# A change to a kernel

A Trainium2 kernel in raw Bass. Each change is traced through the code before it is run; then its result is given, and at the end why.

## The inputs

From the reference program:

~~~python
D_MODEL = 1024
BATCH = 1
SEQ = 256
DEPTH = 1
DEC_BATCH = 8
DEC_SEQ = 1
PAST_LEN = 1024
PAGE_SIZE = 128
SSM_EXPAND = 2
D_INNER = SSM_EXPAND * D_MODEL
SSM_HEAD_DIM = 64
SSM_HEADS = D_INNER // SSM_HEAD_DIM
SSM_GROUPS = 4
SSM_HEADS_PER_GROUP = SSM_HEADS // SSM_GROUPS
D_STATE = 128
CONV_WIDTH = 4
CONV_DIM = D_INNER + 2 * SSM_GROUPS * D_STATE
SSD_CHUNK = 128
ATTN_HEAD_DIM = 64
HEADS_PER_DIL_GROUP = 4
DIL_GROUPS = ((128, 1), (512, 4), (2048, 16))
N_ATTN_HEADS = HEADS_PER_DIL_GROUP * len(DIL_GROUPS)
ATTN_WIDTH = N_ATTN_HEADS * ATTN_HEAD_DIM
ATTN_OUT_WIDTH = HEADS_PER_DIL_GROUP * ATTN_HEAD_DIM
PROJ_SIZES = (D_INNER, CONV_DIM, SSM_HEADS, ATTN_WIDTH, ATTN_WIDTH, ATTN_WIDTH, D_MODEL, D_MODEL)
D_IN_PROJ = D_INNER + CONV_DIM + SSM_HEADS + 3 * ATTN_WIDTH + 2 * D_MODEL
N_EXPERTS = 32
TOP_K = 4
D_FF = D_MODEL
SWIGLU_LIMIT = 7.0
SWIGLU_ALPHA = 1.702
MOE_BLOCK = 128
ALPHA = (2.0 * DEPTH) ** 0.25
BETA = (8.0 * DEPTH) ** -0.25
~~~

The reference program's inputs, by name, type and shape:

~~~text
x_prompt: float32 [1, 256, 1024]
x_sample: float32 [8, 1, 1024]
state_ssm: float32 [1, 8, 32, 64, 128]
state_conv: float32 [1, 8, 3, 3072]
cache_kv_w128: float32 [1, 8, 128, 2, 4, 64]
cache_kv_w512: float32 [1, 8, 512, 2, 4, 64]
cache_kv_w2048: float32 [1, 8, 2048, 2, 4, 64]
w_in: float32 [1, 1024, 9504]
conv_w: float32 [1, 4, 3072]
conv_b: float32 [1, 3072]
dt_bias: float32 [1, 32]
a_log: float32 [1, 32]
d_skip: float32 [1, 32]
ssm_norm_g: float32 [1, 2048]
w_out_ssm: float32 [1, 2048, 1024]
w_out_attn: float32 [1, 256, 1024]
w_out: float32 [1, 1024, 1024]
ln1_g: float32 [1, 1024]
ln1_b: float32 [1, 1024]
w_router: float32 [1, 1024, 32]
b_router: float32 [1, 32]
w_gate_up: float32 [1, 32, 1024, 2048]
b_gate_up: float32 [1, 32, 2048]
w_down: float32 [1, 32, 1024, 1024]
b_down: float32 [1, 32, 1024]
ln2_g: float32 [1, 1024]
ln2_b: float32 [1, 1024]
~~~

## The kernel

This version passes the check below. Parts that the changes do not touch are left out, as marked.

~~~python
from contextlib import ExitStack
import numpy as np
import concourse.bass as bass
from concourse import mybir
F32 = mybir.dt.float32
F32R = mybir.dt.float32r
I32 = mybir.dt.int32
U32 = mybir.dt.uint32
ALU = mybir.AluOpType
ACT = mybir.ActivationFunctionType
X = mybir.AxisListType.X
P = 128
D = 1024
KT = D // P
TP, TS = 256, 8
T = TP + TS
INNER, HEADS, HP, NST, GROUPS = 2048, 32, 64, 128, 4
HPG = HEADS // GROUPS
# ... lines 19 to 39 left out
CH = 2048
RING = 5
# ... lines 42 to 52 left out
def bc(ap, shape):
    return ap.broadcast_to(shape)
def build(nc, x_prompt, x_sample, state_ssm, state_conv, cache_kv_w128, cache_kv_w512, cache_kv_w2048, w_in,
# ... lines 56 to 64 left out
    def S(name):
        if name not in sems:
            sems[name] = keep.enter_context(nc.semaphore(name))
        return sems[name]
    class Chain:
        def __init__(self, eng, name):
            self.eng, self.sem, self.n = eng, S(name), 0
        def then(self, ins):
            self.n = self.n + 1
            ins.then_inc(self.sem, 1)
            self.eng.wait_ge(self.sem, self.n)
    with keep:
# ... lines 77 to 102 left out
        with ExitStack() as raw:
            wraw = sb(raw, "wraw", [P, RING, CH])
        with ExitStack() as raw:
            wlow = sb(raw, "wlow", [P, RING, CH], F32R)
        wnat = sb(keep, "wnat", [P, RING, CH])
# ... lines 108 to 120 left out
        SM, XB = 0, 912
        QK = XB + XT * T
        ZA = QK + QT * T
        SA = ZA + ZT * T
# ... lines 125 to 127 left out
        acum = place(SM, "acum", [HEADS, 2, P])
        hcol = place(SM + 256, "hcol", [HEADS, 8])
        dtok = place(SM + 264, "dtok", [P, 6, HEADS])
        feat = place(SM + 456, "feat", [P, 32])
        head4 = place(SM + 488, "head4", [HEADS, HEADS, 4])
        gn = place(SM + 864, "gn", [P, ZT])
        dec1 = place(SM + 880, "dec1", [P, HEADS])
# ... lines 135 to 144 left out
        wdt = place(QK + 1024, "wdt", [P, KT, HEADS])
        wdt_h = place(QK + 1280, "wdt_h", [P, KT, HEADS], F32R)
        wdt_l = place(QK + 1536, "wdt_l", [P, KT, HEADS], F32R)
# ... lines 148 to 150 left out
        dts = place(SA + 3072, "dts", [HEADS, 8, T])
# ... lines 152 to 154 left out
        acb = place(SA, "acb", [P, 3, HPG, P])
# ... lines 156 to 159 left out
        ctile = place(SA + 5632, "ctile", [P, HPG, P])
# ... lines 161 to 195 left out
        selfo = place(SM, "selfo", [TS, NH * DH])
        mix_hi = place(SA + 2176, "mix_hi", [P, 4, D], F32R)
        gates_hi = place(SA + 6272, "gates_hi", [P, KT // 2, TP], F32R)
        gates_lo = place(SA + (KT // 2) * T, "gates_lo", [P, KT // 2, T], F32R)
        keys_of = (keys01[:, 0], keys01[:, 1], keys2[:, :, :])
        vsel = (vsel0[:, :, :], vsel1[:, :, :], vsel2[:, :, :])
        own_rows = ident[:, :].rearrange("p (q r) -> p q r", r=QW)
        wmx = place(XX, "wmx", [P, 2, CH])
        wmh = place(XX + 2 * CH, "wmh", [P, 4, CH])
        lns = place(XX + 6 * CH, "lns", [QW + TS, 2, 512])
        bdn = place(XX + 6 * CH, "bdn", [P, D])[BLK:BLK + NE, :]
        moe = ExitStack()
        xres = sb(moe, "xres", [P, 3, D])
        lnp = sb(moe, "lnp", [P, 2, D])
        fifth_a = sb(moe, "fifth_a", [P, CH])
        sb(moe, "moe_gap", [P, QK - 6144 - D])
        x1 = sb(moe, "x1", [P, 3, D])
        lg = sb(moe, "lg", [P, 3, NE])
        wr = sb(moe, "wr", [P, KT, NE])
        br = sb(moe, "br", [P, NE])
        lncol = sb(moe, "lncol", [P, KT])
        bw = sb(moe, "bw", [P, NE])
        mx = sb(moe, "mx", [P, 3, 8])
        ix = sb(moe, "ix", [P, 3, 8], U32)
        ixf = sb(moe, "ixf", [P, 3, 8])
        gate = sb(moe, "gate", [P, 3, TOPK])
        gsum = sb(moe, "gsum", [P, 3])
        with ExitStack() as behind:
            hu = sb(behind, "hu", [P, 2, KT * QW])
        with ExitStack() as behind:
            ysamp = sb(behind, "ysamp", [QW + TS, 512])
        pick = sb(moe, "pick", [P, 3, TOPK, NE])
        pick2 = sb(moe, "pick2", [P, 3, TOPK, NE])
        mask = sb(moe, "mask", [P, 3, NE])
        gm = sb(moe, "gm", [P, 3, NE])
        fifth_b = sb(moe, "fifth_b", [P, CH])
        gmT = sb(moe, "gmT", [P, T])[BLK:BLK + NE, :]
        strict = sb(moe, "strict", [P, P])
        ecol = sb(moe, "ecol", [P, NE])
        with ExitStack() as behind:
            gtok = sb(behind, "gtok", [P, TP])
        limits = sb(moe, "limits", [P, TOPK, NE])
        above = sb(moe, "above", [P, TOPK, NE])
        spare64 = sb(moe, "spare64", [P, NE])
        first64 = sb(moe, "first64", [P, NE])
        fold = sb(moe, "fold", [P, NE])
        lpart = sb(moe, "lpart", [P, T])
        cnt = sb(moe, "cnt", [P, 4, NE])
        slot = sb(moe, "slot", [P, 3, NE])
        sl = sb(moe, "sl", [P, 3])
        sl0 = sb(moe, "sl0", [P, 3, 2])
        blkbase = sb(moe, "blkbase", [P, 1])
        ovc = sb(moe, "ovc", [1, MAX_OV, NE])
        tabf = sb(moe, "tabf", [1, MAX_BLK + 5])
        tab = sb(moe, "tab", [1, MAX_BLK + 5], I32)
        lnst = sb(moe, "lnst", [P, 3, 16])
        oneh = sb(moe, "oneh", [P, 3, BLK])
        ohg = sb(moe, "ohg", [P, 3, 2, BLK])
        gcol = sb(moe, "gcol", [P, 3])
        xst = sb(moe, "xst", [P, 2, KT, QW])
        bcur = sb(moe, "bcur", [P, 2 * KT])
        gsam = sb(moe, "gsam", [P, BLK])
        orow = sb(moe, "orow", [P, 512])
        sums = sb(moe, "sums", [TS, 8])
        oneh1 = sb(moe, "oneh1", [P, 3, BLK])
        spare = sb(moe, "spare", [P, 3, CH])
        x1T = [xres[:, t, 0:KT * r].rearrange("p (k i) -> p k i", k=KT) for t, r in ((0, P), (1, P), (2, TS))]
        part_cols = (slice(0, P), slice(P + TS, T), slice(P, P + TS))
        moe.close()
        hturn = place(0, "hturn", [P, 2 * 2 * KT * QW])
        hb = place(D, "hb", [P, 2 * 2 * KT * QW])
        orow_last = place(D, "orow_last", [P, 512])
        gtok_last = place(D + 512, "gtok_last", [P, TP])
        gsam_last = place(D + 512 + TP, "gsam_last", [P, BLK])
        sg = place(2 * D, "sg", [P, 2, KT * QW])
        hst = place(2 * D + 512, "hst", [P, KT, 2, QW])
        xst1 = orow.rearrange("p (h k r) -> p h k r", h=2, r=QW)
        hst_last = xst.rearrange("p h k r -> p (h k r)").rearrange("p (k h r) -> p k h r", h=2, r=QW)
        sb(keep, "arena", [P, ARENA])
# ... lines 275 to 288 stand in the diff
            if u < 4:
                return 2 * INNER + 256 * u
            if u < 12:
                return INNER + 256 * (u - 4)
            if u < 20:
                return 256 * (u - 12)
# ... lines 295 to 301 stand in the diff
            return 30 <= m < 58
        def lows_before(m):
            return sum(by_pool(i) == by_pool(m) for i in range(m + 1))
        MIX_ACT = ("w4", "w5", "g4", "w6", "g6", "w7")
        MIX_DVE = ("g4", "g6", "w4", "w5", "w6", "w7")
        def mix_high_ready(eng, what):
            eng.wait_ge(S("high_done"), NT + MIX_ACT.index(what) + 1)
        def mix_low_ready(eng, what):
            eng.wait_ge(S("low_done"), lows_before(NT - 1) + MIX_DVE.index(what) + 1)
        def mix_part(ring, k):
            return ring[:, native_slot(N_SSM + N_ATT + k // 2), (k % 2) * D:(k % 2 + 1) * D]
        def mix_high(k):
            return mix_hi[:, (3, 2, 0, 1)[k - 4], :]
        def moe_slot(m):
            return (whm[:, 0:2, :], wmh[:, 0:2, :], wmh[:, 2:4, :], wmx[:, :, :], None, wnat[:, 0:2, :], wnat[:, 2:4, :],
                    spare[:, 0:2, :], None)[m % PLACES]
        def in_halves(m):
            return m % PLACES in SPLIT_PLACES
        def moe_half(m, a_):
            if m % PLACES == SPLIT_PLACES[0]:
                return (fifth_a, fifth_b)[a_][:, :]
            if m % PLACES == SPLIT_PLACES[1]:
                return (wnat[:, 4, :], spare[:, 2, :])[a_]
            return moe_slot(m)[:, a_, :]
        def moe_sem(m):
            return S(f"moe_in{m % PLACES}")
        def moe_landed(eng, m, rep=0):
            parts = 2 if in_halves(m) else 1
            eng.wait_ge(moe_sem(m), 16 * parts * (m // PLACES + 1) + 16 * parts * rep)
        def first_chunk(b):
            return PAIR * b - 2
        def gate_up_done(eng, b):
            eng.wait_ge(S("chunk_used"), GU_CH if isinstance(b, int) and b == 0 else PAIR * b + 2)
        block = keep.enter_context(nc.Block())
        @block.sync
        def _(sp):
            def load(n, dst, src):
                sp.dma_start(dst, src).then_inc(S(f"raw_landed{n % RING}"), 16)
            def move_cache(n):
                b, part = divmod(n, 6)
                gi, i, of = (2, part, 4) if part < 4 else (5 - part, 0, 1)
                w = DIL[gi][0]
                row = 2 * HG * DH
                words = (w - 1) * row // of
                src = caches[gi][0, b].rearrange("w t h e -> (w t h e)")[row + i * words:row + (i + 1) * words]
                dst = sample_kv[gi][0, b].rearrange("w t h e -> (w t h e)")[i * words:(i + 1) * words]
                sp.dma_start(dst.rearrange("(p c) -> p c", p=P), src.rearrange("(p c) -> p c", p=P)).then_inc(
                    S("copies_out"), 16)
            sp.dma_start(x_tok[:, 0:2, :], x_prompt[0].rearrange("(t p) d -> p t d", p=P)).then_inc(S("x_in"), 16)
            sp.dma_start(x_tok[0:TS, 2, :], x_sample.rearrange("b s d -> (b s) d")).then_inc(S("x_in"), 16)
            pieces = iter(range(6 * TS))
            def decay_in(it):
# ... lines 354 to 361 stand in the diff
                return t.rearrange("f p b -> p f b")
            def by_head(t):
                return t.rearrange("f (s l) b -> (f s) (l b)", l=16)
            def state_in(b):
                if b >= HSN:
                    sp.wait_ge(S("hs_read"), b - HSN + 1)
                    sp.wait_ge(S(f"hs_out{b % HSN}"), 16 * (b // HSN))
                sp.dma_start(hs[:, b % HSN, :, :].rearrange("p l n -> p (l n)"), state_dram(state_ssm, b)).then_inc(S(f"hs_in{b % HSN}"), 16)
            def state_back(b):
                sp.wait_ge(S("hnew_ready"), b + 1)
                sp.dma_start(state_dram(sample_ssm, b), hs[:, b % HSN, :, :].rearrange("p l n -> p (l n)")).then_inc(S(f"hs_out{b % HSN}"), 16)
            for u in range(N_PROJ):
                if u == 2:
                    sp.dma_start(rows[0:CW, :], conv_w[0]).then_inc(S("rows_in"), 16)
                    sp.dma_start(rows[CW:CW + 1, :], conv_b).then_inc(S("rows_in"), 16)
                    sp.dma_start(rows[5:29, :], state_conv[0].rearrange("b j c -> (b j) c")).then_inc(S("rows_in"), 16)
                    sp.dma_start(wdt[:, :, :], w_in_v[:, :, DT_COL:DT_COL + HEADS]).then_inc(S("wdt_in"), 16)
                    sp.dma_start(gn_rows[:, :], ssm_norm_g[0].rearrange("(a b) -> a b", b=P)).then_inc(S("rows_in"), 16)
# ... lines 380 to 391 stand in the diff
                    decay_in((u - 13) // 2)
                if u == 5:
                    of_quarter = b_gate_up[0].rearrange("e (b q n) -> q e b n", b=4, q=NQ)
                    for q in range(NQ):
                        sp.dma_start(bgu_rows[QW * q:QW * q + NE, :, :], of_quarter[q]).then_inc(S("rows_in"), 16)
                if u == 18:
                    sp.wait_ge(S("ctmp_done"), XT // 2)
                    to_prompt = prompt_conv[0, 0].rearrange("j (f q c) -> q j f c", q=NQ, c=QW)
                    to_samples = sample_conv[0, :, 2, :].rearrange("b (f q c) -> q b f c", q=NQ, c=QW)
                    for q in range(NQ):
                        at = QW * q + QW - TS
                        sp.dma_start(to_prompt[q], tail[at - 3:at, :, :]).then_inc(S("conv_out"), 16)
                        sp.dma_start(to_samples[q], tail[at:at + TS, :, :]).then_inc(S("conv_out"), 16)
                    sp.dma_start(sample_conv[0, :, 0:2, :], state_conv[0, :, 1:3, :]).then_inc(S("conv_out"), 16)
                if u in (10, 14):
                    state_in((u - 10) // 4)
                elif u == 17:
                    with nc.allow_non_contiguous_dma(reason="eight tokens"):
                        sp.wait_ge(S("conv_done"), 12)
                        sp.dma_start(by_feature(x_scratch), xbc[:, X0:X0 + ZT, TP:T]).then_inc(S("xs_out"), 16)
                        sp.wait_ge(S("xs_out"), 16)
                        sp.dma_start(xdts[:, :, :].rearrange("p l b -> p (l b)"), by_head(x_scratch)).then_inc(S("xs_in"), 16)
                elif u >= 19 and u % 2:
                    if u < 19 + 2 * TS:
                        state_back((u - 19) // 2)
                    if u == 17 + 2 * TS:
                        with nc.allow_non_contiguous_dma(reason="eight tokens"):
                            sp.wait_ge(S("hs_read"), TS)
                            sp.dma_start(by_head(y_scratch), ysum[:, :, :].rearrange("p l b -> p (l b)")).then_inc(S("ysc_out"), 16)
                            sp.wait_ge(S("ysc_out"), 16)
                            sp.dma_start(ysf[:, :, :], by_feature(y_scratch)).then_inc(S("ysc_in"), 16)
                elif u >= 20 and u < 20 + 2 * (TS - HSN):
                    state_in((u - 16) // 2)
            def native(i):
                if i < RING:
                    sp.wait_ge(S("tile_done"), 2 * (N_PROJ - RING + i) + 2)
                else:
                    sp.wait_ge(S("native_used"), i - RING + 1)
                dst = wnat[:, native_slot(i), :]
                if i < N_SSM:
                    pair, half = divmod(i, 2)
                    dst = dst.rearrange("p (k c) -> p k c", k=KT)
                    src = w_out_ssm[0, half * D:half * D + D, pair * 256:pair * 256 + 256].rearrange("(k p) c -> p k c", p=P)
                elif i == N_SSM:
                    dst = dst.rearrange("p (a c) -> p a c", a=2)
                    src = w_out_attn[0].rearrange("(a p) c -> p a c", p=P)
                else:
                    r = 256 * (i - N_SSM - N_ATT)
                    dst = dst.rearrange("p (a c) -> p a c", a=2)
                    src = w_out[0, r:r + 256, :].rearrange("(a p) c -> p a c", p=P)
                sp.dma_start(dst, src).then_inc(S(f"native_landed{native_slot(i)}"), 16)
            for i in range(RING):
                native(i)
                for _ in range(3):
                    move_cache(next(pieces))
            sp.wait_ge(S("kvtok_ready"), 2)
            sp.wait_ge(S("qkvs_ready"), 2)
            for gi, (w, _) in enumerate(DIL):
                for kv in range(2):
                    f = 6 * kv + 2 * gi
                    if w == P:
                        sp.dma_start(prompt_kv[gi][0, 0, :, kv].rearrange("t h e -> t (h e)"),
                                     kvtok[:, 1, f:f + 2, :].rearrange("p f c -> p (f c)")).then_inc(S("kv_out"), 16)
                    else:
                        sp.dma_start(prompt_kv[gi][0, 0, w - TP:w, kv].rearrange("(t p) h e -> p t (h e)", p=P),
                                     kvtok[:, :, f:f + 2, :].rearrange("p t f c -> p t (f c)")).then_inc(S("kv_out"), 16)
                    sp.dma_start(sample_kv[gi][0, :, w - 1, kv].rearrange("b h e -> b (h e)"),
                                 qkvs[:, 6 + f:8 + f, :].rearrange("b f c -> b (f c)")).then_inc(S("kv_out"), 16)
            for i in range(RING, N_SSM + N_ATT + N_OUT):
                native(i)
                move_cache(next(pieces))
                if i < N_SSM:
                    move_cache(next(pieces))
            def gate_up(m, e, j):
                rows_ = wgu[bass.ds(e, 1), j * 256:(j + 1) * 256, :]
                if in_halves(m):
                    for a_ in range(2):
                        sp.dma_start(moe_half(m, a_), rows_.rearrange("e (p a) n -> p (e a) n", a=2)[:, a_, :]).then_inc(
                            moe_sem(m), 16)
# ... lines 471 to 521 left out
            with sp.If(more):
                with sp.Fori(NE, nblk) as b:
                    e = sp.value_load(tab[0:1, bass.ds(b, 1)], min_val=0, max_val=NE - 1)
                    before = sp.value_load(tab[0:1, bass.ds(b - 1, 1)], min_val=0, max_val=NE - 1)
                    block_chunks(b, first_chunk(FREE_BLOCK), e, before, PAIR)
# ... lines 527 to 544 left out
        def _(pool):
# ... lines 546 to 563 left out
            def c_tile(gi):
                pool.wait_ge(S("cexp_done"), gi + 1)
                ct = xbc[:, C0 + gi, P:2 * P].unsqueeze(1)
                g.tensor_tensor(ctile[:, :, :], ctile[:, :, :], bc(ct, [P, HPG, P]), ALU.mult).then_inc(
                    S("ctile_ready"), 1)
            def low(m):
                if by_pool(m):
                    pool.wait_ge(S("high_done"), m + 1)
                    g.tensor_tensor(half_of(wlow, m), half_of(wraw, m), high_of(m).bitcast(F32),
                                    ALU.subtract).then_inc(S("low_pool"), 1)
            for it in range(2 * GROUPS):
# ... lines 575 to 580 left out
            for gi in range(GROUPS):
# ... lines 582 to 585 left out
                if gi == 1:
                    pool.wait_ge(S("yz_ready"), GROUPS + 1)
# ... lines 588 to 590 left out
            pool.wait_ge(S("pssm_out"), 16 * GROUPS)
            g.iota(sback[:, :], [[-1, P]], base=P, channel_multiplier=0,
                   allow_small_or_imprecise_dtypes=True).then_inc(S("rel_ready"), 1)
            pool.wait_ge(S("ysq_sum"), GROUPS)
# ... lines 595 to 598 left out
            with nc.allow_non_contiguous_dma(reason="one column per partition"):
                g.dma_start(wr[:, :, :], w_router[0].rearrange("(k p) e -> p k e", p=P)).then_inc(S("router_w"), 16)
                g.dma_start(br[:, :], b_router.broadcast_to([P, NE])).then_inc(S("router_w"), 16)
# ... lines 602 to 608 left out
            for gi, (w, _) in enumerate(DIL):
                if w > TP:
                    dst = prompt_kv[gi][0, 0, 0:w - TP].rearrange("(p a) t h e -> p a (t h e)", p=P)
                    g.dma_start(dst, bc(zero[:, :].unsqueeze(1), [P, (w - TP) // P, 512])).then_inc(
# ... lines 613 to 636 left out
                g.tensor_copy(gcol[:, :], gm[:, :, bass.ds(e, 1)].rearrange("p t e -> p (t e)")).then_inc(
                    S("gcol_ready"), 1)
                g.tensor_copy(bcur[:, :], bgu[:, :, bass.ds(e, 1)].rearrange("p f e -> p (f e)")).then_inc(
                    S("bcur_ready"), 1)
            pool.wait_ge(*reached("slot_ready"))
            row_in_block(0, 0)
            row_in_block(1, 1)
            pool.wait_ge(*reached("gm_ready"))
            columns(0)
            pool.wait_ge(*reached("table_ready"))
            nblk = pool.value_load(tab[0:1, MAX_BLK + 3:MAX_BLK + 4], min_val=NE, max_val=MAX_BLK)
            with pool.Fori(1, nblk) as b:
                e = expert_of(b)
                pool.wait_ge(S("ohg_ready"), b)
                pool.wait_ge(S("bias_added"), b)
                columns(e)
                e2 = expert_of(b + 1)
                pool.wait_ge(S("oneh_ready"), b + 1)
                row_in_block(b + 1, e2)
            pool.wait_ge(S("copies_out"), 16 * 6 * TS)
            pool.wait_ge(S("zeros_out"), 32)
        @block.scalar
        def _(act):
            a = nc.scalar
            own = Chain(act, "act_chain")
            for k in range(KT):
                act.wait_ge(S("xT_psum"), k + 1)
                a.activation(xh[:, k, :], bank[(k + 4) % 8][:, 0:T], ACT.Copy).then_inc(S("xh_done"), 1)
            def high(m):
                raw_ready(act, m // 2)
                if m >= HL:
                    act.wait_ge(S("tile_done"), m - HL + 1)
                a.activation(high_of(m), half_of(wraw, m), ACT.Copy).then_inc(S("high_done"), 1)
            raw_ready(act, 0)
            a.activation(high_of(0)[:, 0:4, :], half_of(wraw, 0)[:, 0:4, :], ACT.Copy).then_inc(S("high_done"), 1)
            for m in range(1, HL):
                high(m)
                if m == 1:
                    act.wait_ge(S("wdt_in"), 16)
                    a.activation(wdt_h[:, :, :], wdt[:, :, :], ACT.Copy).then_inc(stage("wdt_high"), 1)
            act.wait_ge(*reached("params_psum"))
            for i in range(2):
                a.activation(cs[:, 12 * i:12 * i + 12, 0:29], bank[i][:, 0:12 * 32].rearrange(
                    "p (f c) -> p f c", c=32)[:, :, 0:29], ACT.Copy).then_inc(S("params_ready"), 1)
            a.activation(gn[:, :], bank[3][:, 0:ZT], ACT.Copy).then_inc(S("params_ready"), 1)
            def slot(m):
                act.wait_ge(S("tile_done"), m + 1)
                out = bank[6 + m % 2][:, 0:T]
                if m < XT:
                    u, k = divmod(m, 2)
                    act.wait_ge(S("params_ready"), 3)
                    if u >= 3:
                        act.wait_ge(S("conv_done"), u - 2)
                    w = cs[:, conv_tile(m), :]
                    a.activation(xbc[:, m, :], out, ACT.Copy)
                    a.activation(ctmp[:, u % 3, k, :], out, ACT.Identity, bias=w[:, 4:5], scale=w[:, 3:4]).then_inc(
                        S("bank_free"), 1)
                elif m < Q_AT:
                    a.activation(zz[:, m - Z_AT, :], out, ACT.Silu).then_inc(S("bank_free"), 1)
                elif m < G_AT:
                    a.activation(qkv[:, m - Q_AT, :], out, ACT.Copy).then_inc(S("bank_free"), 1)
                else:
                    a.activation(gates[:, m - G_AT, :], out, ACT.Sigmoid).then_inc(S("bank_free"), 1)
                if m + HL < NT:
                    high(m + HL)
            def conv_silu(u):
                act.wait_ge(S("ctmp_done"), u + 1)
                a.activation(xbc[:, 2 * u:2 * u + 2, :], ctmp[:, u % 3, :, :], ACT.Silu).then_inc(S("conv_done"), 1)
            for u in range(XT // 2):
                slot(2 * u)
                slot(2 * u + 1)
                if u == 0:
                    act.wait_ge(*reached("dt_abs"))
                    own.then(a.activation(dts[:, 1, :], dts[:, 1, :], ACT.Exp))
                    a.activation(dts[:, 1, :], dts[:, 1, :], ACT.Ln, bias=1.0).then_inc(S("dt_ln"), 1)
                    act.wait_ge(S("cols_in"), 48)
                    a.activation(hcol[:, 2:3], hcol[:, 1:2], ACT.Exp).then_inc(S("dt_ln"), 1)
                if u == 1:
                    act.wait_ge(*reached("acum_ready"))
# ... lines 716 to 722 stand in the diff
                                 ACT.Copy).then_inc(S("dtok_ready"), 1)
                    a.activation(feat[:, :], bank[1][:, 0:32], ACT.Copy).then_inc(S("dtok_ready"), 1)
                    a.activation(dec1[:, :], bank[2][:, 0:HEADS], ACT.Copy).then_inc(S("dtok_ready"), 1)
                if u >= 2:
                    conv_silu(u - 2)
            slot(XT)
            conv_silu(10)
            slot(XT + 1)
            conv_silu(11)
            def ssd_prepare(it):
                gi, c = divmod(it, 2)
                act.wait_ge(S("ssd_prep"), it + 1)
                if it >= 2:
                    act.wait_ge(S("ssd_state"), it - 1)
                a.activation(btok[:, it % 2, :], bank[1][:, 0:P], ACT.Copy).then_inc(S("btok_ready"), 1)
                act.wait_ge(S(f"acb_in{it % 3}"), 16 * (it // 3 + 1))
                lm = acb[:, it % 3, :, :]
                if c == 1:
                    if gi:
                        act.wait_ge(S("ssd_y"), it - 1)
                    a.activation(ctile[:, :, :], lm, ACT.Exp).then_inc(S("cexp_done"), 1)
                    act.wait_ge(S("cexp_done"), gi + 1)
                for h in range(HPG):
                    hh = gi * HPG + h
                    last = a.activation(lm[:, h, :], lm[:, h, :], ACT.Relu, bias=dtok[:, 2 + c, hh:hh + 1], scale=-1.0)
                own.then(last)
                a.activation(lm, lm, ACT.Exp, scale=-1.0).then_inc(S("lexp_done"), 1)
            def first_state(gi):
                act.wait_ge(S("ssd_state"), 2 * gi + 1)
                if gi:
                    act.wait_ge(S("ssd_y"), 2 * gi)
                    act.wait_ge(S("hT_ready"), gi)
                a.activation(s0[:, :], bank[5], ACT.Copy).then_inc(S("s0_ready"), 1)
            def state_out(gi):
                act.wait_ge(S("hturn_psum"), gi + 1)
                a.activation(hT[:, :], bank[5], ACT.Copy).then_inc(S("hout_ready"), 1)
                act.wait_ge(S("hout_ready"), gi + 1)
                act.dma_start(prompt_ssm[0, 0, gi * HPG:(gi + 1) * HPG].rearrange("(i q) p n -> (q p) i n", q=2),
                              hT[:, :].rearrange("p (i n) -> p i n", n=P)).then_inc(S("pssm_out"), 16)
            slot(26)
            act.wait_ge(*reached("bcrow_psum"))
            a.activation(bcrow[:, :], bank[3][:, 0:2 * P], ACT.Copy).then_inc(S("bcrow_ready"), 1)
            ssd_prepare(0)
            for it in range(2 * GROUPS):
                m = 26 + 4 * it
                if it == 3:
                    act.wait_ge(S("conv_out"), 16 * 9)
                    act.wait_ge(S("conv_done"), 12)
                if it:
                    slot(m)
                if it % 2 == 1:
                    first_state(it // 2)
                slot(m + 1)
                if it >= 2 and it % 2 == 0:
                    state_out(it // 2 - 1)
                if it + 1 < 2 * GROUPS:
                    ssd_prepare(it + 1)
                slot(m + 2)
                slot(m + 3)
            act.wait_ge(S("ssd_y"), 2 * GROUPS)
            act.wait_ge(S("ssd_state"), 2 * GROUPS)
            slot(58)
            slot(59)
            def squares(gi):
                act.wait_ge(S("yz_ready"), (3, 3, 4, 5)[gi])
                if gi >= 2:
                    act.wait_ge(S("ss_psum"), gi - 1)
                a.activation(ysq[:, gi % 2, :, :], zz[:, 4 * gi:4 * gi + 4, :], ACT.Square).then_inc(S("ysq_ready"), 1)
            slot(60)
            slot(61)
            state_out(GROUPS - 1)
            slot(62)
            squares(0)
            slot(63)
            squares(1)
            slot(64)
            slot(65)
            squares(2)
# ... lines 801 to 823 left out
            act.wait_ge(S("yz_ready"), GROUPS + 1)
# ... lines 825 to 834 left out
            act.wait_ge(S("pssm_out"), 16 * GROUPS)
# ... lines 836 to 889 left out
            act.dma_start(lnp[:, 0, :], ln1_g.broadcast_to([P, D])).then_inc(S("xres_in"), 16)
            act.dma_start(lnp[:, 1, :], ln1_b.broadcast_to([P, D])).then_inc(S("xres_in"), 16)
# ... lines 892 to 901 left out
            def gates_split(k):
                act.wait_ge(S("merge_done"), k // 2 + 1)
                act.wait_ge(S("branch_b"), KT // 2)
                a.activation(gates_hi[:, k - 4:k - 2, :], gates[:, k:k + 2, 0:TP], ACT.Copy).then_inc(S("high_done"), 1)
# ... lines 906 to 931 left out
            act.dma_start(lnp[:, 0, :], ln2_g.broadcast_to([P, D])).then_inc(S("ln2_in"), 16)
            act.dma_start(lnp[:, 1, :], ln2_b.broadcast_to([P, D])).then_inc(S("ln2_in"), 16)
            for i, row in enumerate((ln2_g, ln2_b)):
                for half, (at, n) in enumerate(((0, QW), (QW, TS))):
                    act.dma_start(lns[at:at + n, i, :], row[:, 512 * half:512 * half + 512].broadcast_to([n, 512])).then_inc(
# ... lines 937 to 951 left out
            def gate_rows(b, at=2, tok=gtok, sam=gsam):
                act.wait_ge(S("gt_done"), b + 1)
                a.activation(tok[:, :], bank[at][:, 0:TP], ACT.Copy)
                a.activation(sam[0:BLK, 0:TS], bank[at][0:BLK, TP:T], ACT.Copy)
                a.activation(sam[BLK:P, QW:QW + TS], bank[at][BLK:P, TP:T], ACT.Copy).then_inc(S("gt_ready"), 1)
# ... lines 957 to 987 left out
        def _(dve):
# ... lines 989 to 994 left out
            def low(m):
# ... lines 996 to 998 left out
                v.tensor_tensor(half_of(wlow, m), half_of(wraw, m), high_of(m).bitcast(F32), ALU.subtract).then_inc(
                    S("low_done"), 1)
            raw_ready(dve, 0)
            own.then(v.tensor_copy(high_of(0)[:, 4:8, :], half_of(wraw, 0)[:, 4:8, :]))
            dve.wait_ge(S("high_done"), 1)
            for ks in (slice(0, 4), slice(4, 8)):
                v.tensor_tensor(half_of(wlow, 0)[:, ks, :], half_of(wraw, 0)[:, ks, :],
# ... lines 1006 to 1016 left out
            own.then(v.tensor_scalar(dts[:, 0, :], bank[4][0:HEADS, 0:T], hcol[:, 0:1], None, ALU.add))
# ... lines 1018 to 1022 left out
            own.then(v.tensor_tensor(stprod[:, :, :, :], cs[:, :, 5:29].rearrange("p f (b j) -> p f b j", j=CW - 1),
                                     bc(cs[:, :, 0:CW - 1].unsqueeze(2), [P, XT, TS, CW - 1]), ALU.mult))
# ... lines 1025 to 1029 left out
            for c in range(2):
                own.then(v.tensor_tensor_scan(acum[:, c, :], ones[0:HEADS, :], dts[:, 3, c * P:(c + 1) * P], 0.0,
                                              ALU.mult, ALU.add))
            for c in range(2):
                last = v.tensor_scalar(dts[:, 4, c * P:(c + 1) * P], acum[:, c, :], acum[:, c, P - 1:P], None,
                                       ALU.subtract)
            last.then_inc(stage("acum_ready"), 1)
            v.tensor_copy(dts[:, 7, 0:8], dts[:, 2, TP:T]).then_inc(S("dt_ready"), 1)
            v.tensor_scalar(dts[:, 6, HEADS:2 * HEADS], ident[0:HEADS, 0:HEADS], hcol[:, 3:4], None, ALU.mult).then_inc(
                S("dt_ready"), 1)
            v.tensor_copy(head4[:, :, :], bc(ident[0:HEADS, 0:HEADS].unsqueeze(2), [HEADS, HEADS, 4])).then_inc(
                S("dt_ready"), 1)
            dve.wait_ge(S("dt_exp"), 3)
            v.tensor_tensor(dts[:, 5, 0:TP], dts[:, 4, 0:TP], dts[:, 2, 0:TP], ALU.mult).then_inc(S("dt_ready"), 1)
            v.tensor_scalar(dts[:, 6, 0:HEADS], ident[0:HEADS, 0:HEADS], hcol[:, 4:5], None, ALU.mult).then_inc(
                S("dt_ready"), 1)
            steps = Chain(dve, "conv_steps")
            def convolve(u):
# ... lines 1048 to 1050 left out
                for m in range(1, CW):
                    for k in range(2):
                        t = ctmp[:, u % 3, k, :]
                        last = v.scalar_tensor_tensor(out=t[:, m:TP], in0=xbc[:, 2 * u + k, 0:TP - m],
                                                      scalar=cs[:, f + k, 3 - m:4 - m], in1=t[:, m:TP], op0=ALU.mult,
# ... lines 1056 to 1058 left out
                t = ctmp[:, u % 3, :, TP:T]
# ... lines 1060 to 1073 left out
            xs_ = xbc[:, X0:X0 + ZT, TP:T]
            v.tensor_tensor(xskip[:, :, :], xs_, bc(feat[:, 16:32].unsqueeze(2), [P, ZT, TS]), ALU.mult)
            def per_head(ap, n):
                return bc(ap.unsqueeze(2), [P, HPG, n])
            def ssd_prepare(it):
                gi, c = divmod(it, 2)
                heads = slice(gi * HPG, (gi + 1) * HPG)
# ... lines 1081 to 1090 left out
            def ssd_scores(it):
                dve.wait_ge(S("cbm_ready"), it + 1)
                dve.wait_ge(S("lexp_done"), it + 1)
                lm = acb[:, it % 3, :, :]
                v.tensor_tensor(lm, lm, bc(cbm[:, it % 2, :].unsqueeze(1), [P, HPG, P]), ALU.mult).then_inc(
# ... lines 1096 to 1108 left out
            def decayed_state(gi):
# ... lines 1110 to 1113 left out
                own.then(v.tensor_tensor(h, s0[:, :].rearrange("p (h e) -> p h e", e=HP),
                                         per_head(dec1[:, gi * HPG:(gi + 1) * HPG], HP), ALU.mult))
            def all_rows(b, at):
                return bc(bank[2 + b % 2][:, at:at + P].unsqueeze(1), [P, ZT, P])
            def new_state(b):
                dve.wait_ge(S("bc_psum"), b + 1)
                if b == 0:
                    dve.wait_ge(S("xs_in"), 16)
                    own.then(v.tensor_tensor(xdts[:, :, :], xdts[:, :, :], bc(feat[:, 0:TS].unsqueeze(1), [P, ZT, TS]),
# ... lines 1123 to 1136 left out
            for it in range(2 * GROUPS):
# ... lines 1138 to 1144 left out
                if it + 1 < 2 * GROUPS:
# ... lines 1146 to 1155 left out
                if it and it + 1 < 2 * GROUPS:
                    ssd_scores(it + 1)
            low(62)
            ssd_finish(2 * GROUPS - 1)
            low(63)
            dve.wait_ge(S("y_done"), 2 * GROUPS)
            dve.wait_ge(S("bank_free"), Q_AT)
            for i in range(ZT // 2):
                if i == 4:
# ... lines 1165 to 1167 left out
                    v.tensor_tensor(zz[:, :, TP:T], zz[:, :, TP:T], xs_, ALU.mult).then_inc(S("yz_ready"), 1)
                if i in (2, 5):
                    low(64 + i // 5)
                z = zz[:, 2 * i:2 * i + 2, 0:TP]
                last = v.tensor_tensor(z, z, xbc[:, X0 + 2 * i:X0 + 2 * i + 2, 0:TP], ALU.mult)
# ... lines 1173 to 1194 left out
            dve.wait_ge(S("ss_psum"), GROUPS)
# ... lines 1196 to 1203 left out
            for gi in range(GROUPS):
# ... lines 1205 to 1302 left out
            v.tensor_tensor(ss[:, :, :], ss[:, :, :], bc(sst[:, 0, :].unsqueeze(2), [TS, NH, P + 1]),
# ... lines 1304 to 1311 left out
            own.then(v.tensor_tensor(ss[:, :, :], ss[:, :, :], bc(sst[:, 7, :].unsqueeze(2), [TS, NH, P + 1]), ALU.mult))
# ... lines 1313 to 1323 left out
            v.tensor_tensor(sown[:, :, :].rearrange("p r (h e) -> p r h e", e=DH),
                            bank[5].rearrange("p (r h e) -> p r h e", r=2, e=DH),
                            bc(own_head[:, :].unsqueeze(1).unsqueeze(3), [P, 2, HG, DH]), ALU.mult).then_inc(
                S("sown_ready"), 1)
            dve.wait_ge(*reached("so_psum"))
            v.tensor_copy(oT[:, :, TP:T], bank[4][:, 0:2 * TS].rearrange("p (f b) -> p f b", b=TS)).then_inc(
# ... lines 1330 to 1350 left out
            def gates_low(k):
                mix_high_ready(dve, f"g{k}")
                v.tensor_tensor(gates_lo[:, k - 4:k - 2, 0:TP], gates[:, k:k + 2, 0:TP],
# ... lines 1354 to 1411 left out
            def chosen(lo, hi):
                n = hi - lo
                own.then(v.tensor_tensor(pick[:, lo:hi, :, :], bc(ecol[:, :].unsqueeze(1).unsqueeze(1), [P, n, TOPK, NE]),
                                         bc(ixf[:, lo:hi, 0:TOPK].unsqueeze(3), [P, n, TOPK, NE]), ALU.is_equal))
# ... lines 1416 to 1424 left out
            def first_one_hot(n, at, lo, hi):
                return v.tensor_tensor(at[:, lo:hi, :], bc(iota64[:, :].unsqueeze(1), [P, hi - lo, BLK]),
# ... lines 1427 to 1456 left out
            def each_tile(ap):
                return bc(ap.unsqueeze(1), [P, 3, NE])
# ... lines 1459 to 1464 left out
            own.then(v.tensor_tensor(above[:, :, :], bc(total.unsqueeze(1), [P, TOPK, NE]), limits[:, :, :], ALU.is_gt))
# ... lines 1466 to 1480 left out
            own.then(v.tensor_tensor(gate[:, :, :], gate[:, :, :], bc(gsum[:, :].unsqueeze(2), [P, 3, TOPK]), ALU.mult))
            own.then(v.tensor_tensor(pick2[:, :, :, :].rearrange("p t j e -> p (t j) e"),
                                     pick[:, :, :, :].rearrange("p t j e -> p (t j) e"),
                                     bc(gate[:, :, :].rearrange("p t j -> p (t j)").unsqueeze(2), [P, 3 * TOPK, NE]),
# ... lines 1485 to 1489 left out
            own.then(v.tensor_tensor(ovc[:, :, :], ovc[:, :, :], bc(incl[0:1, :].unsqueeze(1), [1, MAX_OV, NE]),
# ... lines 1491 to 1501 left out
            def one_hot(n):
                dve.wait_ge(S("sl_ready"), n + 1)
                dve.wait_ge(S("ohg_ready"), n)
                v.tensor_tensor(oneh[:, :, :], bc(iota64[:, :].unsqueeze(1), [P, 3, BLK]),
                                bc(sl[:, :].unsqueeze(2), [P, 3, BLK]), ALU.is_equal).then_inc(S("oneh_ready"), 1)
            def gated(b, at=oneh):
                dve.wait_ge(S("oneh_ready"), b + 1)
                dve.wait_ge(S("gcol_ready"), b + 1)
                v.tensor_tensor(ohg[:, :, :, :], bc(at[:, :, :].unsqueeze(2), [P, 3, 2, BLK]),
                                bc(gcol[:, :].unsqueeze(2).unsqueeze(3), [P, 3, 2, BLK]), ALU.mult).then_inc(
                    S("ohg_ready"), 1)
            def hidden(b, at=0):
# ... lines 1514 to 1518 left out
                v.tensor_tensor(hb[:, :].rearrange("p (h f r) -> p h f r", h=2, r=QW),
                                hturn[:, :].rearrange("p (h f r) -> p h f r", h=2, r=QW),
                                bc(bcur[:, :].unsqueeze(1).unsqueeze(3), [P, 2, 2 * KT, QW]), ALU.add).then_inc(
# ... lines 1522 to 1595 left out
        def _(pe):
# ... lines 1597 to 1612 left out
            def project(m):
# ... lines 1614 to 1627 left out
                last.then_inc(S("tile_done"), 1)
# ... lines 1629 to 1638 left out
            for k in range(KT):
                out = bank[4][0:HEADS, 0:T]
# ... lines 1641 to 1649 left out
            for a_, k in enumerate((2, 3, 5)):
                for c in range(2):
                    src = acum[:, c, :] if k == 3 else dts[:, k, c * P:(c + 1) * P]
                    o = (2 * a_ + c) * HEADS
                    tr(bank[0][:, o:o + HEADS], src, ident[0:HEADS, 0:HEADS])
            mm(bank[1][:, 0:16], head4[:, :, :].rearrange("h a q -> h (a q)"), dts[:, 7, 0:16], start=True, stop=True)
            for q in range(2):
                mm(bank[1][q * HP:(q + 1) * HP, 16:32], ones[0:HEADS, 0:HP],
                   dts[:, 6, HEADS:2 * HEADS].rearrange("h (f q) -> h q f", q=2)[:, q, :], start=True, stop=True)
            mm(bank[2][:, 0:HEADS], ones[0:HEADS, :], dts[:, 6, 0:HEADS], start=True, stop=True).then_inc(stage("dt_psum"), 1)
# ... lines 1660 to 1676 left out
            def ssd_finish(it):
# ... lines 1678 to 1687 left out
                for h in range(HPG):
                    q, f = h % 2, h // 2
                    out = bank[4][q * HP:(q + 1) * HP, f * P:(f + 1) * P]
                    last = mm(out, xdt[:, it % 2, h * HP:(h + 1) * HP], acb[:, it % 3, h, :], start=True, stop=(c == 0))
# ... lines 1692 to 1700 left out
            def bc_rows():
                for gi in range(GROUPS):
# ... lines 1703 to 1706 left out
            def bc_spread(b):
# ... lines 1708 to 1711 left out
                for gi in range(GROUPS):
# ... lines 1713 to 1727 left out
            for it in range(1, 2 * GROUPS):
# ... lines 1729 to 1731 left out
                if it + 1 < 2 * GROUPS:
# ... lines 1733 to 1739 left out
            turn_state(GROUPS - 1)
# ... lines 1741 to 1747 left out
            pe.wait_ge(S("y_done"), 2 * GROUPS)
# ... lines 1749 to 1757 left out
            pe.wait_ge(S("hout_ready"), GROUPS)
# ... lines 1759 to 1766 left out
            for gi in range(GROUPS):
# ... lines 1768 to 1772 left out
            def sample_turns():
                pe.wait_ge(*reached("norm_done"))
                for f in range(QT):
                    if f < 16:
                        last = tr(bank[f // 4][0:TS, (f % 4) * P:(f % 4 + 1) * P], qkv[:, f, TP:T], ident[:, :])
                    else:
                        last = mm(bank[0][QW:QW + TS, (f - 16) * P:(f - 15) * P], qkv[:, f, TP:T], ident[:, :],
# ... lines 1780 to 1938 left out
            for k in range(KT):
                for q in range(NQ):
                    last = mm(bank[4][QW * q:QW * q + TS, 0:256], gates[:, k, TP:T], w[k // 2][:, k % 2, 256 * q:256 * q + 256],
# ... lines 1942 to 1960 left out
            def rank_of(at, m, s, first, final):
                return mm(bank[6][:, at * NE:(at + 1) * NE], m[:, :], mask[:, s, :], start=first, stop=final)
            def of_quarter(t, q):
                return x1[:, t, :].rearrange("p (j q i a) -> p q j a i", q=NQ, i=QW, a=2)[:, q, :, :, :]
            def first_rows(ts, first, final):
                if first:
# ... lines 1967 to 1969 left out
                pe.wait_ge(S("x1_done"), 4 if first else 6)
                for h in range(2):
                    for t in ts:
                        for q in range(NQ):
                            last = mm(bank[4 + h][q * QW:(q + 1) * QW, 0:256], oneh[:, t, h * QW:(h + 1) * QW],
                                      of_quarter(t, q), start=(first and t == ts[0]), stop=(final and t == ts[-1]))
# ... lines 1976 to 2025 left out
            def experts_bias():
# ... lines 2027 to 2031 left out
                for half in range(2):
                    mm(bank[7][QW * half:QW * half + TS, :], gmT[:, TP:T], bdn[:, 512 * half:512 * half + 512],
# ... lines 2034 to 2090 left out
            def combine(b, final, first=False):
# ... lines 2092 to 2095 left out
                for t in range(2):
                    for half in range(2):
                        rows_ = slice(BLK * half, BLK * half + BLK)
                        last = mm(bank[3 + 2 * t + half], tok[rows_, t * P:(t + 1) * P], out[rows_, :], start=first,
# ... lines 2100 to 2102 left out
                last = mm(bank[7][0:BLK, :], sam[:, :], out[:, :], start=first, stop=final)
# ... lines 2104 to 2162 left out
_OUTS = ([(1, TP, D), (TS, 1, D), (1, 1, HEADS, HP, NST), (1, 1, CW - 1, CONV_DIM)]
         + [(1, 1, w, 2, HG, DH) for w in _KV]
         + [(1, TS, HEADS, HP, NST), (1, TS, CW - 1, CONV_DIM)]
         + [(1, TS, w, 2, HG, DH) for w in _KV])
def kernel(**inputs):
# ... lines 2168 to 2171 left out
    for name in _INS:
        a = np.ascontiguousarray(inputs[name])
        arrays[f"in_{name}_dram"] = a
        args.append(nc.dram_tensor(f"in_{name}_dram", a.shape, mybir.dt.from_np(a.dtype), kind="ExternalInput").ap())
    for i, shape in enumerate(_OUTS):
        args.append(nc.dram_tensor(f"out_{i}_dram", shape, F32, kind="ExternalOutput").ap())
# ... lines 2178 to 2180 left out
~~~

## The check

Each version is built for the chip and then run in the instruction-level simulator with its race detector on. The run must end, and the outputs must be finite and agree with the reference within bounds. A version can fail by a data race, a semaphore race, a deadlock, NaN or inf, wrong values, a read of memory that it has not written, or a refusal by the build. The simulator fills memory that was never written with NaN and refuses most reads of bytes that still belong to an earlier tile. The race detector takes semaphore waits and drains, with what follows from them, as order. Queue order serves between TensorE's matmuls and transposes, except in the row-tile case below; on another engine it does not order a compute instruction's write after an earlier compute instruction's read, whatever the distance. It also counts as data races, when nothing orders them, two engines on one PSUM bank and 32-partition quadrant, reads included; two matmuls from different row tiles of one tiling mode into one bank and quadrant; and two Pool instructions in which different Q7 cores both read or both write the same 16 partitions, the cores being counted from each operand's start partition. A wait on an engine's compute instruction covers its earlier compute instructions. Most reads of SBUF or PSUM bytes last written under another tensor's name are refused, padding included.

## Change 1, to the kernel above

~~~diff
--- before.py
+++ after.py
@@ -275,14 +275,25 @@
         w_in_v = w_in[0].rearrange("(k p) n -> p k n", p=P)
         wgu = w_gate_up[0]
         wdn = w_down[0]
-        def raw_ready(eng, n):
+        def load_of(u):
+            return u - u % RING % 2 if 2 <= u < 32 and u % RING < 4 else u
+        def units_of(u):
+            return 2 if load_of(u + 1) == u else 1
+        def raw_ready(eng, u):
+            n = load_of(u)
             eng.wait_ge(S(f"raw_landed{n % RING}"), 16 * (n // RING + 1))
+        def raw_place(ring, u):
+            first, n = load_of(u), units_of(load_of(u))
+            at = ring[:, first % RING:first % RING + n, :].rearrange("p a w -> p (a w)")
+            return at.rearrange("p (k n) -> p k n", k=KT)
         def native_slot(i):
             return (i + 2) % RING
         def native_ready(eng, i):
             eng.wait_ge(S(f"native_landed{native_slot(i)}"), 16 * (i // RING + 1))
         def half_of(ring, m):
-            return ring[:, (m // 2) % RING, :].rearrange("p (k n) -> p k n", k=KT)[:, :, (m % 2) * P:(m % 2) * P + P]
+            u = m // 2
+            at = (u - load_of(u)) * 256 + (m % 2) * P
+            return raw_place(ring, u)[:, :, at:at + P]
         def high_of(m):
             return wh[:, m % HL, :].rearrange("p (k n) -> p k n", k=KT)
         def w_in_col(u):
@@ -295,7 +306,7 @@
             return DT_COL + HEADS + 256 * (u - 20)
         def conv_tile(f):
             return 16 + f if f < X0 else f - X0
-        a_scratch = nc.dram_tensor("a_scratch", (HEADS, TP), F32, kind="Internal").ap()
+        a_scratch = nc.dram_tensor("a_scratch", (GROUPS, 2, HPG, P), F32, kind="Internal").ap()
         x_scratch = nc.dram_tensor("x_scratch", (ZT, P, TS), F32, kind="Internal").ap()
         y_scratch = nc.dram_tensor("y_scratch", (ZT, P, TS), F32, kind="Internal").ap()
         def by_pool(m):
@@ -354,8 +365,8 @@
                 gi, c = divmod(it, 2)
                 if it >= 3:
                     sp.wait_ge(S("ssd_y"), it - 2)
-                src = a_scratch[gi * HPG:(gi + 1) * HPG, c * P:(c + 1) * P].unsqueeze(0).broadcast_to([P, HPG, P])
-                sp.dma_start(acb[:, it % 3, :, :], src).then_inc(S(f"acb_in{it % 3}"), 16)
+                src = a_scratch[gi, c].rearrange("h l -> (h l)").unsqueeze(0).broadcast_to([P, HPG * P])
+                sp.dma_start(acb[:, it % 3, :, :].rearrange("p h l -> p (h l)"), src).then_inc(S(f"acb_in{it % 3}"), 16)
             def state_dram(t, b):
                 return t[0, b].rearrange("h (q p) n -> (h q) (p n)", q=4)
             def by_feature(t):
@@ -380,12 +391,13 @@
                     sp.wait_ge(S("x_in"), 32)
                     sp.wait_ge(S("rows_in"), 64)
                 if u >= RING:
-                    sp.wait_ge(S("tile_done"), 2 * (u - RING) + 2)
+                    sp.wait_ge(S("tile_done"), 2 * (u + units_of(u) - 1 - RING) + 2)
                     if 5 < u < 17 or u > 33 or (u >= 18 and u % 2 == 0):
                         move_cache(next(pieces))
-                load(u, wraw[:, u % RING, :].rearrange("p (k n) -> p k n", k=KT), w_in_v[:, :, w_in_col(u):w_in_col(u) + 256])
+                if load_of(u) == u:
+                    load(u, raw_place(wraw, u), w_in_v[:, :, w_in_col(u):w_in_col(u) + 256 * units_of(u)])
                 if u == 9:
-                    sp.wait_ge(S("a_out"), 16)
+                    sp.wait_ge(S("a_out"), 16 * GROUPS)
                 if u in (9, 11, 13):
                     decay_in((u - 9) // 2)
                 elif u >= 19 and u % 2 and u < 13 + 4 * GROUPS:
@@ -716,7 +728,9 @@
                     a.activation(dts[:, 4, 0:TP], dts[:, 4, 0:TP], ACT.Exp, scale=-1.0).then_inc(S("dt_exp"), 1)
                     a.activation(hcol[:, 4:5], acum[:, 1, P - 1:P], ACT.Exp).then_inc(S("dt_exp"), 1)
                     a.activation(dts[:, 7, 8:16], dts[:, 3, TP:T], ACT.Exp).then_inc(S("dt_exp"), 1)
-                    act.dma_start(a_scratch, acum[:, :, :].rearrange("h c l -> h (c l)")).then_inc(S("a_out"), 16)
+                    for gi in range(GROUPS):
+                        act.dma_start(a_scratch[gi].rearrange("c h l -> h c l"), acum[gi * HPG:(gi + 1) * HPG, :, :]).then_inc(
+                            S("a_out"), 16)
                 if u == 3:
                     act.wait_ge(*reached("dt_psum"))
                     a.activation(dtok[:, :, :], bank[0][:, 0:6 * HEADS].rearrange("p (a h) -> p a h", a=6),
~~~

### Trace

1. Hunks in order.
 - Hunk 1 adds `load_of`, `units_of` and `raw_place`, and rewrites `raw_ready` and `half_of`. It touches `wraw`, `wlow` (both [P, 5, 2048]) and semaphores `raw_landed0..4`.
 - Hunk 2 reshapes DRAM `a_scratch` from (32, 256) to (4, 2, 8, 128).
 - Hunk 3 changes the source and destination patterns of `decay_in` (`acb`, `acb_in`).
 - Hunk 4 changes the `tile_done` wait, issues a load only where `load_of(u) == u`, and waits for `a_out` at 64.
 - Hunk 5 replaces one store from `acum` by four, each adding 16 to `a_out`.

2. `load_of`, by hand. `u - u % RING % 2` is `u - ((u % 5) % 2)`, applied when 2 <= u < 32 and u % 5 < 4.
 - u=0, 1: themselves. u=2: 2%5=2, %2=0, gives 2. u=3: 3%2=1, gives 2. u=4: itself.
 - u=5: 0, gives 5. u=6: 1, gives 5. u=7: 7. u=8: 7. u=9: itself.
 - u=30: 30. u=31: 1, gives 30. u=32 and above: themselves.
 Pairs are (2,3), (5,6), (7,8), (10,11), (12,13), (15,16), (17,18), (20,21), (22,23), (25,26), (27,28), (30,31). `units_of(u)` is 2 for the first of a pair and 1 otherwise; for the second, such as u=3, `load_of(4)` is 4, so 1. For u=1, `load_of(2)` is 2, so 1.

3. Do the two units of a pair have adjacent columns in `w_in`? `w_in_col`: u<4 gives 4096+256u; 4 to 11 gives 2048+256(u-4); 12 to 19 gives 256(u-12); 20 on gives DT_COL+32+256(u-20). The boundaries are 3/4, 11/12 and 19/20. Pairs (2,3), (10,11), (12,13), (17,18) and (20,21) stay within one range, and no pair straddles a boundary. Each load of 512 columns is therefore the right 512 columns. The last pair (30,31) starts at DT_COL+32+2560, inside the 4352 columns that follow (3*768+2048, units 20 to 36). N_PROJ is 37: 24 tiles of conv, 16 of z, 18 of qkv, 16 of gates make 74 tiles.

4. Layout. `raw_place` for a pair takes `ring[:, s:s+2, :]`, flattens to 4096 elements and views it as k=8 by n=512. Slots are 0 and 1, or 2 and 3, so `first % 5 + 2` is at most 4. The two slots are adjacent in the tile, so "p a w -> p (a w)" merges. `half_of`: u=2 gives at 0 or 128; u=3 gives at 256 or 384. Width 128 within 512 columns: correct. A single gives k=8, n=256, at 0 or 128, as before.

 The important difference is that a half of unit 3 now lies in both slots: row k occupies elements 512k+256 on, so k 0..3 are in slot 2 and k 4..7 in slot 3. A unit of a pair therefore shares both slots with its partner. For `wlow` the same view is used.

5. Waits for the raw load. `raw_ready(eng, u)` uses n = `load_of(u)`: sem n%5, value 16*(n//5+1). With pairs, which loads increment `raw_landed{s}`? Load n=2 increments sem 2. Sem 3 would be incremented by u=3, 8, 13, ... . These do not load themselves until 32 or more: u=33 is 33%5=3, itself a load, waiting for 16*(33//5+1)=16*7=112 on `raw_landed3`. How many increments does `raw_landed3` see? u=3, 8, 13, 18, 23 and 28 are all second members (13%5=3, `load_of`=12; 18 gives 17; 23 gives 22; 28 gives 27). Thus the only load with n%5=3 is u=33, giving 16 in total.

6. The same count for slot 1: u=1 loads itself (1<2). u=6, 11, 16, 21, 26, 31 are second members: no loads. u=36 is at least 32, so it loads, with n%5=1, and waits for 16*(36//5+1)=128. Increments on `raw_landed1` are u=1 and u=36: 32 in total. Slots 0, 2 and 4: 0, 5, ..., 35 all load; 2, 7, ..., 32 all load (32: itself); 4, 9, ..., 34 all load. Those counts agree.

7. Could `load` increment by something else? The printed `load` is `sp.dma_start(dst, src).then_inc(S(f"raw_landed{n % RING}"), 16)`, with n=u, unchanged by the diff. The only call printed is under `if load_of(u) == u`. Could another line raise `raw_landed3`? Lines 354 to 361 and 380 to 391 stand in the diff, so the hunk shows all of the loop except unchanged printed lines, and none raises it. Could N_PROJ be below 34, so that u=33 is never asked for? `for m in range(1, HL)` and `if m + HL < NT` make `high` run over every tile from 1 on, and `slot(65)` shows tiles beyond 64. From the sizes, NT is 74, so `high(66)` calls `raw_ready(act, 33)`: `wait_ge(S("raw_landed3"), 112)`, against a total of 16. That wait never passes. `high(72)` would likewise wait for 128 on `raw_landed1`, against 32.

8. Which earlier places read these semaphores? For u=3, `raw_ready` uses n=2 and waits `raw_landed2` >= 16; for u=8, n=7, `raw_landed2` >= 32; for u=31, n=30, `raw_landed0` >= 112, met by the seven loads 0, 5, ..., 30. All of these are met, so the run proceeds to unit 33.

9. Slot reuse. The load at u=5 covers slots 0 and 1 and waits for 2*(5+1-5)+2=4, so units 0 and 1 are done. At u=7 the value is 8, units 0 to 3. At u=30 it is 2*(30+1-5)+2=54, units 0 to 26, which covers pair (25,26). At the end of the paired range the layout changes: u=32 is single, writes slot 2, and waits for 2*(32-5)+2=56, tiles 0 to 55, units through 27. Slot 2 also holds rows k=0..3 of unit 28 (step 4), tiles 56 and 57. Does anything else order those reads before load 32?
 - `low(56)` and `low(57)` belong to Pool (`30 <= m < 58`) and read `half_of(wraw, m)`. A `tile_done` of 56 covers only the lows that tiles up to 55 needed.
 - Another order could come through Pool's per-`it` work or through `state_back(6)`, which waits on `hnew_ready` at 7. The Pool loop at 575 to 580 and most of the DVE and PE loops are left out, so the edge cannot be confirmed or excluded.
 - The same shape returns at u=35: it waits for 62 while slot 0 holds part of unit 31 (tiles 62 and 63).
 This is a real possible data race, not closed.

10. The `a_scratch` path. Store gi writes `a_scratch[gi]` as "c h l -> h c l", shape [8, 2, 128], from `acum[8gi:8gi+8, :, :]`, also [8, 2, 128]. The source starts at partitions 0, 8, 16 and 24; it is a DMA operand, so compute-engine partition rules do not arise. `decay_in` then reads `a_scratch[gi, c]` flattened to 1024 contiguous words, h outer and l inner, broadcast to 128 partitions and written to `acb[:, it % 3]` flattened to 1024. The content matches the old one.

11. `a_out`: four stores add 64, and SP waits for 16 * GROUPS = 64 at u=9, before `decay_in(0)`. Only the full sum passes, so the Trainium skill's DMA page warning about two DMAs sharing a semaphore does not bite here: no intermediate value is waited on in printed lines. Closed.

12. Progress to the hang. Does SP itself issue load 33? It waits for `tile_done` 58, which does not need unit 33, so it can. That load gives `raw_landed3` its only 16. ACT is an in-order queue and stops at `high(66)`; later slots never free their banks, `tile_done` stops short of 74, and `native` for i=4 waits for 2*N_PROJ=74. Nothing breaks the wait.

13. Weighing. The `raw_landed3` count (16 against 112) is certain on every schedule and rests on printed lines. The overlap of load 32 with Pool's reads of unit 28 would come earlier in the run, so a data race is the strong alternative, but its order depends on left-out waits. The column, layout and `a_scratch` changes hold. The forecast is that the run stops with ACT waiting for ever on `raw_landed3`, with a data race on `wraw` slot 2 as the second possibility.

Verdict before the run: it deadlocks (chance of passing: 2 in 100).

### Result

The version failed with a data race.

~~~text
RaceCondition: Single-core race (core 0)
WRITE(wraw) without proper synchronization with prior op READ(wlow) which is PE instruction #1622, but this WRITE is only synchronized with PE instructions through #1619. The current op is SDMA packets on HWDGE queue of SP (qSPDynamicHW) engines 0,1,2,3,4,5,6,7,8,9,10,11,12,13,14,15 (#84 on engine 0).
Prior Instruction I-4865 :  PE Matmult out=[dt.float32@psum_set+3072:[[4096, 128], [1, 264]]] in=[dt.float32r@xh_set:[[2112, 128], [1, 264]], dt.float32r@wlow_set+4352:[[10240, 128], [1, 128]]] start_tensor_calc=False stop_tensor_calc=False tile_size=(128, 128) tile_position=(0, 0) 
Current Instruction I-194 :  SP DMACopy out=[dt.float32@wraw_set+4096:[[10240, 128], [256, 8], [1, 256]]] in=[dt.float32@in_w_in_dram_set+8224:[[9504, 128], [1216512, 8], [1, 256]]] queue=qSPDynamicHW mode=Copy oob_is_err=True cce_op=AluOpType.bypass single_packet=False ant_dge_precooked=True  update:S[raw_landed2]+=16
~~~

## Trying a fix

Step 9 had this load, slot and wait, but named Pool's reads of `wraw`, not this read. The SP write at `wraw` +4096 is load 32 into slot 2; PE's `wlow` read at +4352 is unit 28, tile 56, k=0. The wait of 56 leaves tiles 56 and 57 uncovered. Load 35 needs 64, not 62; steps 5 to 7's `raw_landed` counts need mending too.

~~~diff
--- before.py
+++ after.py
@@ -282,5 +282,5 @@
         def raw_ready(eng, u):
             n = load_of(u)
-            eng.wait_ge(S(f"raw_landed{n % RING}"), 16 * (n // RING + 1))
+            eng.wait_ge(S(f"raw_landed{n % RING}"), 16 * sum(load_of(i) == i for i in range(n % RING, n + 1, RING)))
         def raw_place(ring, u):
             first, n = load_of(u), units_of(load_of(u))
@@ -392,5 +392,6 @@
                     sp.wait_ge(S("rows_in"), 64)
                 if u >= RING:
-                    sp.wait_ge(S("tile_done"), 2 * (u + units_of(u) - 1 - RING) + 2)
+                    before = load_of(u + units_of(u) - 1 - RING)
+                    sp.wait_ge(S("tile_done"), 2 * (before + units_of(before)))
                     if 5 < u < 17 or u > 33 or (u >= 18 and u % 2 == 0):
                         move_cache(next(pieces))
~~~

Load 32 now waits for 58 and load 35 for 64; every other wait keeps its value. Unit 33 waits for 16 on `raw_landed3` and unit 36 for 32 on `raw_landed1`, which are the loads issued. The later waits need only units already loaded, and earlier pairs have the same lead, so a new deadlock is unlikely. What remains is a left-out wait or another fault late in the run that the race hid. Chance of passing: 88 in 100.

The patched version passed the check.

The run confirms both hunks together: the waits at 58 and 64, and the counted `raw_landed` waits. It proves neither alone, and the patched version was not run on a chip. It is a cure, since each wait ends at the last unit stored in the slot. Loads 32 and 35 give up their overlap with tiles 56, 57 and 62, 63; the pairing stays. No other printed place needs mending.

## Why change 1 failed

By the code, a slot may be refilled only after the last unit with rows in it. Before the change each unit had its own slot, so `2 * (u - RING) + 2` named that unit. A landing wait must likewise count the loads really issued.

A chip is exposed: the Trainium skill's architecture page says engines run in parallel, ordered only by semaphores, so the DMA may overwrite weights still to be read.

The trace in hindsight. Step 13 ranked the hang first. Yet ACT calls `high(64)` before `high(66)`, and `high(64)` needs load 32 to have landed, so load 32 always precedes the stall.

Step 9 had the right load, slot and wait, but left the matter open: "the edge cannot be confirmed or excluded". It looked for Pool's reads of `wraw` only. The printed `wlow` allocation reuses those bytes, and `last.then_inc(S("tile_done"), 1)` is the tile's own matmul, so a wait of 56 cannot cover the matmuls of tile 56. The trace never raised those reads.

The hang of steps 5 to 7 recounts correctly, but no run reached it.

To carry over. When ring loads are merged into pairs that share slots, check every refill, single or paired, against the last unit still stored in any slot that it writes, including readers through a tensor that overlays it; the places where pairs give way to singles are where a count by unit number can fall short. When two faults are found, check which one the other's wait must already have passed.
